# A change to a kernel

A Trainium2 kernel in Tile. Each change is traced through the code before it is run; then its result is given, and at the end why.

## The inputs

From the reference program:

~~~python
D_MODEL = 1024
BATCH = 1
SEQ = 256
DEPTH = 2
GRID_W = 64
CTX_LEN = 256
EPS = 1e-6
N_MOD = 6
SSD_HEADS = 16
SSD_HEAD_DIM = 64
SSD_INNER = SSD_HEADS * SSD_HEAD_DIM
SSD_GROUPS = 4
SSD_STATE = 128
SSD_CONV = 5
SSD_CHUNK = 128
SSD_BC = SSD_GROUPS * SSD_STATE
SSD_CONV_DIM = SSD_INNER + 2 * SSD_BC
SSD_STATE_COLS = SSD_CONV_DIM + 2 * SSD_HEADS
CF_CH = 1024
CF_KERNEL = 31
AB_IN = SSD_INNER + SSD_STATE_COLS + 2 * CF_CH
AB_OUT = SSD_INNER + CF_CH
HG_HEADS = 8
HG_DK = 128
HG_DV = D_MODEL // HG_HEADS
HG_KEY = HG_HEADS * HG_DK
HG_VAL = HG_HEADS * HG_DV
HG_CHUNK = 64
HG_IN = HG_KEY + 2 * HG_VAL + 2 * HG_KEY
N_EXPERTS = 16
N_EXPERT_GROUPS = 4
EXPERTS_PER_GROUP = N_EXPERTS // N_EXPERT_GROUPS
TOP_K = 2
D_EXPERT = 512
N_EVEN = (DEPTH + 1) // 2
N_ODD = DEPTH // 2
kernel_name = "hybrid_ssd_conformer_hgrn2_moe_dit"
~~~

The reference program's inputs, by name, type and shape:

~~~text
x: float32 [1, 256, 1024]
c: float32 [1, 1024]
ctx: float32 [1, 256, 1024]
c_ctx: float32 [1024]
mod_w: float32 [2, 1024, 6144]
mod_b: float32 [2, 6144]
norm_mix_g: float32 [2, 1024]
norm_ffn_g: float32 [2, 1024]
router_w: float32 [1024, 16]
router_b: float32 [16]
moe_w_gate: float32 [2, 16, 1024, 512]
moe_w_up: float32 [2, 16, 1024, 512]
moe_w_down: float32 [2, 16, 512, 1024]
ab_w_in: float32 [1, 1024, 5152]
ssd_conv_w: float32 [1, 5, 2048]
ssd_conv_b: float32 [1, 2048]
ssd_dt_bias: float32 [1, 2, 16]
ssd_a_log: float32 [1, 2, 16]
ssd_d: float32 [1, 16]
ssd_norm_g: float32 [1, 1024]
cf_dw_w: float32 [1, 31, 1024]
cf_dw_b: float32 [1, 1024]
cf_ln_g: float32 [1, 1024]
cf_ln_b: float32 [1, 1024]
ab_w_out: float32 [1, 2048, 1024]
hg_w_in: float32 [1, 1024, 5120]
hg_lb: float32 [2, 1024]
hg_norm_g: float32 [1, 128]
hg_w_out: float32 [1, 1024, 1024]
final_norm_g: float32 [1024]
~~~

## The kernel

This version passes the check below. Parts that the changes do not touch are left out, as marked.

~~~python
from contextlib import ExitStack
import concourse.bass as bass
import concourse.tile as tile
from concourse import mybir
F32 = mybir.dt.float32
BF16 = mybir.dt.bfloat16
F32R = mybir.dt.float32r
I32 = mybir.dt.int32
AF = mybir.ActivationFunctionType
ALU = mybir.AluOpType
AX = mybir.AxisListType
PSUM = bass.MemoryType.PSUM
DRAM = bass.MemoryType.DRAM
D = 1024
EPS = 1e-6
NH = 16
HP = 64
NEXP = 16
def bc(ap, shape):
    return ap.to_broadcast(shape)
# ... lines 21 to 34 left out
    def ring(self, tiles, last=None):
        self.rings.append((list(tiles), len(self.plan) if last is None else self.index[last] + 1))
        self.fill()
    def hold(self, held, fence=None):
        self.held, self.fence = held, fence
        self.fill()
    def until(self, key=None, fence=None):
        self.limit = 1 << 30 if key is None else self.index[key] + 1
        self.fence = fence
        self.fill()
# ... lines 45 to 62 left out
    def get(self, key):
        return self.tiles[key][0]
    def done(self, key):
        _, r, t = self.tiles.pop(key)
        r.append(t)
        self.fill()
def build(tc, I, out, dbg=None, stop=None, marks=None):
    nc = tc.nc
    ctx = ExitStack()
    def mark(label):
        if marks is not None:
            marks.append((label, int(nc.get_next_instruction_name()[2:])))
    PE, DV, SC, GP, SY = nc.tensor, nc.vector, nc.scalar, nc.gpsimd, nc.sync
# ... lines 76 to 79 left out
    def mm(o, l, r, start=True, stop=True):
        PE.matmul(o, l, r, start=start, stop=stop, skip_group_check=True)
    const = ctx.enter_context(tc.tile_pool(name="const", bufs=1))
    ringp = ctx.enter_context(tc.tile_pool(name="ringp", bufs=1))
    wp = ctx.enter_context(tc.tile_pool(name="wp", bufs=2))
    dram = ctx.enter_context(tc.tile_pool(name="dram", bufs=1, space=DRAM))
# ... lines 86 to 88 left out
    def ps_accn(i):
        return ps.tile([128, 512], F32, name=f"acc{i}", tag=f"acc{i}", bufs=1)
    def ps_acc():
        nacc[0] += 1
        return ps_accn(nacc[0] % 4)
    def ps_tr():
        return ps.tile([128, 512], F32, name="tr", tag="tr", bufs=2)
    def ps_y(shape=(128, 512)):
        return ps.tile(list(shape), F32, name="y", tag="y", bufs=2)
# ... lines 98 to 123 left out
        def done(self):
            self.free = True
# ... lines 126 to 159 left out
    TMP = Slots((lambda: wp.tile([128, 512], F32, name="tmp", tag="tmp", bufs=2), 2))
    S = Stream(nc)
# ... lines 162 to 168 left out
        for kh in range(2):
# ... lines 170 to 206 left out
        for hf in range(2):
# ... lines 208 to 212 left out
    moe_last = [("d", l, NEXP - 1, 1) for l in range(2)]
    def plan_hb(b):
        for kh in range(2):
            S.add(("hb", b, kh), rows(hw_in, 512 * kh, 4, 512 * b, 512))
    for hb in range(2):
# ... lines 218 to 225 left out
    for kh in range(2):
        plan_mod(1, 10 + kh)
        for hf in range(2):
            S.add(("ho", hf, kh), rows(hw_out, 512 * kh, 4, 512 * hf, 512))
    plan_moe(1)
    wbase = ctx.enter_context(tc.tile_pool(name="wbase", bufs=1))
    stack_m = ExitStack()
    mid = stack_m.enter_context(tc.tile_pool(name="mid", bufs=1))
# ... lines 234 to 242 left out
    S.ring([ringp.tile([128, 2048], F32, name=f"wring{i}") for i in range(3)])
# ... lines 244 to 251 left out
    def load_rows(name, ap, eng):
        n = ap.shape[0]
        where[name] = pos[0]
        o = 0
        while o < n:
            g, r = divmod(pos[0], 128)
            m = min(n - o, 128 - r)
            eng.dma_start(prow[r:r + m, g, :], ap[o:o + m])
            o += m
            pos[0] += m
    def chunks(ap):
        if len(ap.shape) == 1:
            return ap.rearrange("(k p) -> k p", p=128)
        return ap.rearrange("l (k p) -> (l k) p", p=128)
    jp = tmpc.tile([128, 128], I32, name="jp")
    GP.iota(jp, pattern=[[1, 128]], base=0, channel_multiplier=-1)
    load_rows("mod_b", chunks(I["mod_b"]), SC)
    load_rows("mix_g", chunks(I["norm_mix_g"]), SC)
    load_rows("ffn_g", chunks(I["norm_ffn_g"]), GP)
    load_rows("cf_w", chunks(I["cf_dw_w"][0]), GP)
    load_rows("cf_b", chunks(I["cf_dw_b"][0]), GP)
    load_rows("cf_lng", chunks(I["cf_ln_g"][0]), GP)
    load_rows("cf_lnb", chunks(I["cf_ln_b"][0]), GP)
    load_rows("sc_w", chunks(I["ssd_conv_w"][0]), GP)
# ... lines 276 to 281 stand in the diff
    dtb = const.tile([32, 1], F32, name="dtb")
    GP.dma_start(dtb, I["ssd_dt_bias"][0].rearrange("d (h o) -> (d h) o", o=1))
    def bcast_load(name, ap, n, eng=GP):
        t = const.tile([128, n], F32, name=name)
        eng.dma_start(t, bass.AP(tensor=ap.tensor, offset=ap.offset, ap=[[0, 128], [1, n]]))
# ... lines 287 to 295 left out
        DV.tensor_scalar(t, jp, 0.0, None, op0=op)
        return t
    ident = mask("ident", ALU.is_equal)
# ... lines 299 to 319 left out
    def par(name, i=0, n=1):
        o = where[name] + i
        return pcolf[:, o:o + n]
    modc = [const.tile([128, 48, 2], F32, name=f"modc{l}") for l in range(2)]
# ... lines 324 to 336 left out
        acc = ps_acc()
        for kh in range(2):
# ... lines 339 to 348 left out
    def mod_gain(dst, l, v, gname, k0=0, n=8):
# ... lines 350 to 352 left out
        for _ in row_bcast_steps(dst, col):
            pass
    def row_bcast_steps(dst, col):
        for hf in range(2):
# ... lines 357 to 367 left out
    class Pieces:
        def __init__(self):
            self.lst, self.ready, self.n, self.pos, self.held, self.bufs = [], {}, 0, 0, [], []
        def buffers(self, units, end=None):
            self.bufs.append(([(u[:, 0:1024], u[:, 1024:2048]) for u in units], end))
        def ahead(self):
            while self.n < len(self.lst):
                f = self.lst[self.n]
                r = next((r for r, end in self.bufs if r and (end is None or self.n < end)), None)
                key = getattr(f, "key", None)
# ... lines 378 to 386 left out
        def next(self, keep=False):
            if not keep:
                self.release()
            self.ahead()
            v, r, b = self.ready.pop(self.pos)
            self.pos += 1
            self.held.append((r, b))
# ... lines 394 to 400 stand in the diff
            if w.shape[1] == 8:
                v = w[:, :, 128 * i:128 * i + 128]
# ... lines 403 to 408 left out
        f.key = key
        return f
    mark("norm")
    def unit(pool, name, dt=F32):
        return pool.tile([128, 2048], dt, name=name, tag=name, bufs=1)
    def quarter(u, i):
        return u[i // 4][:, 512 * (i % 4):512 * (i % 4) + 512]
    um = [unit(mid, f"um{i}") for i in range(7)]
# ... lines 417 to 422 left out
    for t in range(4):
        ss = const.tile([128, 1], F32, name="ss", tag="ss", bufs=4)
        SC.activation(wp.tile([128, D], BF16, name="sqd", tag="tmp", bufs=2), xld[t], AF.Square, accum_out=ss)
        r = rstd_of(ss, D, "rst")
        DV.tensor_scalar(xld[t], xld[t], r, None, op0=ALU.mult)
# ... lines 428 to 432 left out
        tmp = wp.tile([128, 512], F32, name="tmp", tag="tmp", bufs=2)
# ... lines 434 to 439 left out
    for hf in range(2):
# ... lines 441 to 443 left out
        xT = [transposed(ps_acc() if j > 1 else ps_y(), 4 * hf + j) for j in range(4)]
# ... lines 445 to 462 left out
    def cm_gemm(acc, w, hh, hl, n=512, c0=0, step=lambda us: None):
# ... lines 464 to 476 left out
        return bass.AP(tensor=a.tensor, offset=a.offset, ap=[list(a.ap[0]), [79, 4], [1, 64]])
    US = Slots((lambda: eap.tile([128, UL], F32, name="u", tag="u", bufs=NU), NU))
    CA = Slots((lambda: eap.tile([128, 572], F32, name="ca", tag="ca", bufs=2), 2))
    SGS = Slots((lambda: eap.tile([128, 512], F32, name="sg", tag="sg", bufs=2), 2))
# ... lines 481 to 489 left out
        sg = sgs.ap
# ... lines 491 to 525 left out
        acc = ACC.main()
        cm_gemm(acc.ap, next_piece(), hh, hl, step=bg)
# ... lines 528 to 530 left out
        acc = slots.main()
        for kh in range(2):
# ... lines 533 to 571 left out
        for _ in range(3):
# ... lines 573 to 612 left out
        for hf in range(2):
            for kh in range(2):
                lst += [piece(("o", part, hf, kh), i, i == 1) for i in range(2)]
    def moe_pieces(l):
        def down(e):
            return [("d", l, e, hf) for hf in range(2)]
        n0 = len(lst)
        keys = []
        for e in range(NEXP):
            keys += [(n, l, e, kh) for n in "gu" for kh in range(2)] + (down(e - 1) if e else [])
        for key in keys + down(NEXP - 1):
# ... lines 624 to 630 stand in the diff
        lst += blk(4 + hb, (GP if hb else DV, GP)) + blk(6 + hb)
        lst += [piece(("hq", j), i, i == 1) for j in (2 * hb, 2 * hb + 1) for i in range(2)]
# ... lines 633 to 639 stand in the diff
    lbc = const.tile([128, 5, 8], F32, name="lbc")
    def lower_bounds():
        h0, h1 = par("hg_lb", 0, 8), par("hg_lb", 8, 8)
        DV.tensor_tensor(lbc[:, 0], h0, h1, op=ALU.max)
        DV.tensor_tensor(lbc[:, 1], h0, lbc[:, 0], op=ALU.subtract)
# ... lines 645 to 671 left out
        SC.activation(e, e, AF.Exp, scale=-1.0)
        yield
        DV.tensor_scalar(mx, xdt, 0.0, None, op0=ALU.max)
        DV.tensor_scalar(zz, e, 2.0, None, op0=ALU.add)
        DV.reciprocal(zz, zz)
        DV.tensor_tensor(zz, zz, e, op=ALU.mult)
        DV.tensor_tensor(z2, zz, zz, op=ALU.mult)
# ... lines 679 to 682 left out
        DV.scalar_tensor_tensor(rr, rr, 1.0, zz, op0=ALU.add, op1=ALU.mult)
# ... lines 684 to 709 left out
    def stile(name, shape, bufs=1, dt=F32):
        return sp.tile(list(shape), dt, name=name, tag=name, bufs=bufs)
    def heads(x):
        return x.rearrange("p c (b q) -> p (c b) q", q=64)
    def hb(x, d, t, h0=0, n=16):
# ... lines 715 to 717 left out
    XD, SEG, SCS = slots("xd", [128, 4, 64], 8), slots("seg", [128, 4, 128], 2), slots("sc", [128, 4, 128], 4)
    SB = [slots(f"sb{d}", [128, 4, 128], 1) for d in range(2)]
# ... lines 720 to 728 left out
        for name, d, t, src in (("b1", 1, 1, None), ("f0", 0, 0, None), ("f1", 0, 1, "f0"), ("b0", 1, 0, "b1"),
                                ("b3", 1, 3, "b0"), ("f2", 0, 2, "f1")):
# ... lines 731 to 795 left out
        sg = yield from SEG.take()
        SC.activation(sg.ap.rearrange("p h l -> p (h l)"), p.ap, AF.Exp)
        p.done()
        while t not in CB:
# ... lines 800 to 887 left out
    og = sto_.enter_context(tc.tile_pool(name="og", bufs=1))
    uo = [unit(og, f"uo{i}", F32R if i < 4 else F32) for i in range(5)]
    oh, ol = ([quarter(uo, 8 * j + c) for c in range(8)] for j in range(2))
# ... lines 891 to 905 left out
        SC.activation(oh[i], sz, AF.Copy, scale=par("ssd_g", i))
# ... lines 907 to 926 left out
        cm_task(lambda acc, i=i: begin(z_gate(i, acc)))
# ... lines 928 to 933 left out
    xp = ctx.enter_context(tc.tile_pool(name="xp", bufs=1, side="right"))
    X = xp.tile([128, 4, D], F32, name="X")
# ... lines 936 to 938 left out
    DV.tensor_reduce(esel, ident.rearrange("p (j i) -> p i j", i=32)[:, 0:16, :], axis=AX.X, op=ALU.add)
    rb2 = xp.tile([128, 2, 16], F32, name="rb2")
    ssq = xp.tile([128, 4, 2], F32, name="ssq")
    rs = xp.tile([128, 4], F32, name="rs")
    epsc = xp.tile([128, 2], F32, name="epsc")
# ... lines 944 to 949 stand in the diff
    LT = Slots()
    LT.kinds = SZ.kinds + YQ.kinds
# ... lines 952 to 958 stand in the diff
        GP.memset(wrg, 0.0)
        for i in sorted(set(streams)):
            DV.tensor_tensor(wrg[:, :, i, 0:16], wr, bc(A4[l][:, :, i:i + 1], [128, 8, 16]), op=ALU.mult)
# ... lines 962 to 970 left out
    def router_pair(X, streams, xg, pr, hf):
        ts, i = (2 * pr, 2 * pr + 1), streams[2 * pr]
        sl, last = slice(512 * hf, 512 * hf + 512), 2 * pr + 2 == len(streams)
# ... lines 974 to 1013 left out
        if hf:
# ... lines 1015 to 1020 left out
            for j, t in enumerate(ts):
                mm(RT["l"].ap[:, 16 * t:16 * t + 16], x.ap[:, 128 * j:128 * j + 128], esel)
            x.done()
            if not last:
# ... lines 1025 to 1031 stand in the diff
        if c < D:
            SC.activation(v[:, c:], v[:, c:], AF.Copy, scale=rs[:, t:t + 1])
# ... lines 1034 to 1040 stand in the diff
    DV.memset(lsel, 0.0)
    for j in range(4):
        DV.memset(lsel[32 * j:32 * j + 1, :], 1.0)
# ... lines 1044 to 1055 left out
        while None in co:
# ... lines 1057 to 1064 left out
        SC.activation(mus.ap, pb.ap, AF.Copy, scale=1.0 / D)
# ... lines 1066 to 1110 left out
    def until(f):
        n = 0
        while not f():
            step()
            n += 1
            assert n < 500
    def tm_block(lhs, nt, sink, parts=1):
        accs, pieces = {}, []
        for s in range(parts):
            ts = range(nt // parts * s, nt // parts * (s + 1))
            accs.update((t, ACC.main()) for t in ts)
            for j in range(4):
# ... lines 1123 to 1135 left out
                if s:
                    P.release(1)
                    P.ahead()
    begin(rows_m2())
    begin(layer_norm())
    for part in (0, 1):
# ... lines 1142 to 1148 stand in the diff
                m = m2r[1 if t < 2 else 0]
                x = OT.now()
                if part:
                    DV.tensor_tensor(x.ap, acc.ap, m[:, sl], op=ALU.mult)
# ... lines 1153 to 1181 left out
    BIG = 1024.0
# ... lines 1183 to 1185 left out
    iot = const.tile([128, 96], F32, name="iot")
    GP.iota(iot, pattern=[[1, 96]], base=1, channel_multiplier=0, allow_small_or_imprecise_dtypes=True)
    tokf = const.tile([128, 2, 4], F32, name="tokf")
    for i in range(2):
        GP.iota(tokf[:, i], pattern=[[256 >> i, 4]], base=-int(BIG), channel_multiplier=2 >> i,
                allow_small_or_imprecise_dtypes=True)
    def beats(dst, v):
        def upper(d):
            DV.tensor_tensor(dst[:, :, d:d + 5 * (3 - d) + 1:5], v[:, :, 0:4 - d], v[:, :, d:4], op=ALU.is_ge)
        def lower(d):
            DV.tensor_tensor(dst[:, :, 4 * d:4 * d + 5 * (3 - d) + 1:5], v[:, :, d:4], v[:, :, 0:4 - d], op=ALU.is_gt)
        for d in (1, 2, 3):
            upper(d)
        for d in (1, 2, 3):
# ... lines 1200 to 1234 stand in the diff
        RT["l"].done()
        for i in sorted(set(streams)):
            t0, n = streams.index(i), streams.count(i)
            DV.tensor_tensor(sco[:, t0:t0 + n], sco[:, t0:t0 + n], bc(rb2[:, i:i + 1], [128, n, 16]), op=ALU.add)
# ... lines 1239 to 1246 left out
        wn, o2, q = (mt(n, [128, nt, 16]) for n in ("wn", "o2", "q"))
        oo = mt("oo", [128, nt, 16], dt=BF16)
        DV.tensor_reduce(gs.rearrange("p t g -> p (t g)"), pr, axis=AX.X, op=ALU.max)
        beats(bt, sel4)
        beats(vb, gs)
        wins_of(wn.rearrange("p t e -> p (t e)"), bt.bitcast(F32))
        wins_of(gw.rearrange("p t g -> p (t g)"), vb)
        DV.tensor_scalar(gw, gw, 3.0, None, op0=ALU.is_equal)
# ... lines 1255 to 1279 stand in the diff
            oh = mt("oneh", [128, nt, CAP], dt=F32R)
            DV.tensor_tensor(oh, bc(iot[:, None, 0:CAP], [128, nt, CAP]), bc(rank, [128, nt, CAP]), op=ALU.is_equal)
            yield
            yield
            p = ps_tr()
            for t in range(nt):
                mm(p[0:CAP, 0:4], oh[:, t], col[:, t], t == 0, t == nt - 1)
# ... lines 1287 to 1295 stand in the diff
                                  in_offset=bass.IndirectOffsetOnAxis(ap=ig[:, :1], axis=0),
                                  bounds_check=T - 1, oob_is_err=False)
        def scatter(y, ir):
            n = GP.indirect_dma_start(out=yD[:, :], out_offset=bass.IndirectOffsetOnAxis(ap=ir[:, :1], axis=0),
                                      in_=y, in_offset=None, bounds_check=2 * T - 1, oob_is_err=False)
# ... lines 1301 to 1303 left out
        IR = {}
# ... lines 1305 to 1312 left out
        def stage_a(e):
            for r in slots(rv[:, :, 0:1, e].bitcast(F32), rv[:, :, 1:5, e]):
                if r is None:
                    yield
            ir, ig, ws = r
            IR[e] = (ir, ws)
            yield
            gather(xg[e % 2], ig)
            yield
# ... lines 1322 to 1326 left out
        def stage_b(e):
            hi, lo = (x.rearrange("p (k l) -> p k l", k=8) for x in xh[2 * (e % 2):2 * (e % 2) + 2])
            XT[e] = (hi, lo)
            pp = []
            for hf in range(2):
                p = ps_tr()
                for c in range(4):
                    k = 4 * hf + c
                    PE.transpose(p[:, CAP * c:CAP * c + CAP], xg[e % 2][:, 128 * k:128 * k + 128], ident[0:CAP, 0:CAP])
                yield
                split(p, hi, lo, slice(4 * hf, 4 * hf + 4))
            yield
        def gemm3(acc, lhs, k0, nk, last):
            for j in range(nk // 2):
                wh, wl = next_piece()
                for q in range(2):
                    k = k0 + 2 * j + q
                    a, b = lhs(k)
                    mm(acc[0:CAP], a, wh[:, q], k == 0, False)
                    mm(acc[0:CAP], a, wl[:, q], False, False)
                    mm(acc[0:CAP], b, wh[:, q], False, k == last)
# ... lines 1348 to 1356 stand in the diff
            SC.activation(s, ag[0:CAP], AF.Silu)
            DV.tensor_tensor(s, s, au[0:CAP], op=ALU.mult)
            for _ in range(5 if e < NEXP - 1 else 1):
                yield
            p = ps_tr()
            for c in range(4):
                PE.transpose(p[:, CAP * c:CAP * c + CAP], s[:, 128 * c:128 * c + 128], ident[0:CAP, 0:CAP])
            yield
            hi, lo = (x.rearrange("p (k l) -> p k l", k=4) for x in ah[2 * (e % 2):2 * (e % 2) + 2])
            split(p, hi, lo, slice(0, 4))
            HT[e] = (hi, lo)
            yield
# ... lines 1369 to 1378 left out
        def down(e):
            hi, lo = HT.pop(e)
            o = mt("yo", [CAP, D], 2)
            ir, ws = IR.pop(e)
# ... lines 1383 to 1389 left out
        def rows_m5():
            for i in sorted(set(streams)):
                for hf in range(2):
                    p = ps_tr()
                    for c in range(4):
                        k = 40 + 4 * hf + c
                        PE.transpose(p[:, 128 * c:128 * c + 128], bc(modc[l][:, k, i:i + 1], [128, 128]), ident)
# ... lines 1397 to 1411 stand in the diff
        run_all()
        begin(stage_a(1))
# ... lines 1414 to 1420 stand in the diff
            hi, lo = XT.pop(e)
            ag, au = ps_acc(), ps_acc()
            lhs = lambda k: (hi[:, k], lo[:, k])
            for _ in gemm3(ag, lhs, 0, 8, 7):
                pass
# ... lines 1426 to 1430 left out
            begin(stage_d(e, ag, au))
            if e:
                for _ in down(e - 1):
                    pass
        run_all()
# ... lines 1436 to 1443 stand in the diff
        nw = [0]
        most = nc.values_load(cnti[0:1, 0:1], min_val=0, max_val=T)
        with tc.If(most > CAP):
            rvD = dram.tile([128, nt * 5, 16], F32, name=f"rvD{l}")
            SY.dma_start(rvD[:, :, :], rv.bitcast(F32).rearrange("p t i e -> p (t i) e"))
            with tc.For_i(0, NEXP, 1) as e:
                col, colr = mt("col", [128, nt, 5]), mt("colr", [128, nt, 4], dt=F32R)
                SY.dma_start(col.rearrange("p t (i o) -> p (t i) o", o=1), rvD[:, :, bass.ds(e, 1)])
                DV.tensor_copy(colr, col[:, :, 1:5])
                def weights(w, r0, n, c0, wd):
                    nw[0] += 1
                    t = ow[nw[0] % 2]
                    src = I[w][l][bass.ds(e, 1), r0:r0 + 128 * n, c0:c0 + wd]
                    SY.dma_start(t, src.rearrange("o (k p) c -> p (o k) c", p=128))
                    return t
                for b in range(1, NB):
# ... lines 1460 to 1462 left out
                    xT = mem["ow"][2][:, 0:8 * CAP].rearrange("p (k l) -> p k l", k=8)
# ... lines 1464 to 1469 left out
                    gu = []
# ... lines 1471 to 1495 left out
    def combine(units, yD, X, streams):
        yt = []
        for t in range(len(streams)):
            y = units[t].rearrange("p (k d) -> p k d", k=2)
            SY.dma_start(y, yD[256 * t:256 * t + 256, :].rearrange("(p k) d -> p k d", k=2))
            yt.append(y)
        S.until()
        for t, y in enumerate(yt):
            a, b = slice(0, 640), slice(640, D)
            GP.tensor_tensor(y[:, 0, b], y[:, 0, b], y[:, 1, b], op=ALU.add)
            DV.tensor_tensor(y[:, 0, a], y[:, 0, a], y[:, 1, a], op=ALU.add)
            DV.tensor_tensor(y[:, 0, a], y[:, 0, a], RT["g", streams[t]][:, a], op=ALU.mult)
            DV.tensor_tensor(y[:, 0, b], y[:, 0, b], RT["g", streams[t]][:, b], op=ALU.mult)
            yield
            DV.tensor_tensor(X[:, t], X[:, t], y[:, 0], op=ALU.add)
            yield y[:, 0]
    def root(x):
        ss, r = (const.tile([128, 1], F32, name=n, tag=n, bufs=4) for n in ("ss", "rt"))
        SC.activation(wp.tile([128, D], BF16, name="sqd", tag="tmp", bufs=2), x, AF.Square, accum_out=ss)
        SC.activation(r, ss, AF.Sqrt, scale=1.0 / D, bias=epsc[:, 0:1])
        return r
    stg = ExitStack()
    hp = stg.enter_context(tc.tile_pool(name="hp", bufs=1, side="right"))
    masks = hp.tile([128, 904], F32, name="masks", tag="masks", bufs=1)
# ... lines 1520 to 1543 left out
    def mods_beside():
        for b in range(8, 9):
            mod_task(1, b)
        for _ in range(4):
# ... lines 1548 to 1554 stand in the diff
    stack_m.close()
    mark("norm1")
    hw = stg.enter_context(tc.tile_pool(name="hw", bufs=1))
    def hwt(name, shape, bufs=1, dt=F32):
        return hw.tile(list(shape), dt, name=name, tag=name, bufs=bufs)
    def fl(x):
        return x.rearrange("p h d -> p (h d)")
    hu = [unit(hw, f"hu{i}") for i in range(8)]
# ... lines 1563 to 1567 left out
    hc = stg.enter_context(tc.tile_pool(name="hc", bufs=1, side="right"))
# ... lines 1569 to 1573 left out
    def half_in(s):
        gain, shift = A1[1], modc[1][:, 0:8, :]
        i = 1 - s
        for kk in range(4):
# ... lines 1578 to 1583 left out
            tmp = wp.tile([128, 512], F32, name="tmp", tag="tmp", bufs=2)
# ... lines 1585 to 1642 left out
        pc = []
# ... lines 1644 to 1748 left out
        c0, c1 = (0, 1) if d == 0 else (1, 0)
# ... lines 1750 to 1762 left out
        pk = yield from k_transposed(a)
# ... lines 1764 to 1782 left out
        pk = yield from k_transposed(b)
# ... lines 1784 to 1810 left out
    def readout(hb):
        while (hb, 1, 0) not in odone or (hb, 1, 1) not in odone:
            yield
        ss = hwt("ss8", [128, 2, 4], 2)
# ... lines 1815 to 1836 left out
        for _ in range(3):
            yield
        pp = []
        for i in range(3):
# ... lines 1841 to 1846 left out
            if i:
                for j in range(2):
# ... lines 1849 to 1852 left out
                    SC.activation(hv, pv, AF.Copy)
                    DV.tensor_tensor(lv, pv, hv.bitcast(F32), op=ALU.subtract)
# ... lines 1855 to 1861 stand in the diff
    for t in range(4):
        next(cb)
        if 1 <= t < 3:
            scaled(t - 1, r[t - 1])
        xn.append(next(cb))
# ... lines 1867 to 1879 left out
    for hb in range(2):
# ... lines 1881 to 1933 left out
    S.ring([hc.tile([128, 2048], F32, name=f"hr{i}", tag=f"hc{i}", bufs=1) for i in "hl"], last=moe_last[1])
    mod_task(1, 9)
    for hf in range(2):
        g = [FS.main() for _ in range(2)]
        def raw(a, acc, g=g, hf=hf):
# ... lines 1939 to 1953 left out
    tw = stw.enter_context(tc.tile_pool(name="tw", bufs=1, side="right"))
    hwt2 = lambda name, shape, bufs=1, dt=F32: tw.tile(list(shape), dt, name=name, tag=name, bufs=bufs)
    mark("out1")
    xg_hu = [hu[3][:, D * t:D * t + D] for t in range(2)]
# ... lines 1958 to 1964 left out
    def out_add(hf, a):
        sl = slice(512 * hf, 512 * hf + 512)
        tmp = quarter(hu, 9 + a)
# ... lines 1968 to 1977 left out
    for kh in range(2):
        mod_task(1, 10 + kh, PS)
        P.ahead()
# ... lines 1981 to 1987 stand in the diff
                for a in range(2):
                    for q in range(2):
                        k = 4 * kh + 2 * i + q
# ... lines 1991 to 1994 left out
                    if kh and i:
                        pend.append(lambda hf=hf, a=a: out_add(hf, a))
# ... lines 1997 to 2003 stand in the diff
    if stop == "mix1":
# ... lines 2005 to 2029 stand in the diff
        "moe_w_gate", "moe_w_up", "moe_w_down", "ab_w_in", "ssd_conv_w", "ssd_conv_b", "ssd_dt_bias",
        "ssd_a_log", "ssd_d", "ssd_norm_g", "cf_dw_w", "cf_dw_b", "cf_ln_g", "cf_ln_b", "ab_w_out",
        "hg_w_in", "hg_lb", "hg_norm_g", "hg_w_out", "final_norm_g"]
_OUTS = [((1, 256, 1024), "float32")]
def kernel(**inputs):
# ... lines 2035 to 2045 left out
    shape, dtype = _OUTS[0]
# ... lines 2047 to 2051 left out
~~~

## The check

Each version is built for the chip and then run in the instruction-level simulator with its race detector on. The run must end, and the outputs must be finite and agree with the reference within bounds. A version can fail by a data race, a semaphore race, a deadlock, NaN or inf, wrong values, a read of memory that it has not written, or a refusal by the build. The simulator fills memory that was never written with NaN and refuses most reads of bytes that still belong to an earlier tile. Tile gives a tile its slot at its first write; tiles of one tag take their slots in the order in which the code first writes them, while other ready work may be reordered; a deadlock over slots is found when the kernel is built.

## Change 1, to the kernel above

~~~diff
--- before.py
+++ after.py
@@ -276,6 +276,7 @@
     load_rows("sc_b", chunks(I["ssd_conv_b"][0]), GP)
     load_rows("ssd_g", chunks(I["ssd_norm_g"][0]), GP)
     load_rows("hg_lb", chunks(I["hg_lb"]), GP)
+    load_rows("fin_g", chunks(I["final_norm_g"]), GP)
     npar = pos[0]
     wdt = const.tile([128, 8, 32], F32, name="wdt")
     GP.dma_start(wdt, rows(w_in, 0, 8, DT0, 32))
@@ -394,7 +395,7 @@
             return v
     P = Pieces()
     next_piece = P.next
-    P.buffers([wbase.tile([128, 2048], F32R, name=f"wb{i}") for i in range(2)])
+    P.buffers([wbase.tile([128, 2048], F32R, name=f"wb{i}", tag=f"wb{i}", bufs=1) for i in range(2)])
     def piece(key, i, last, **kw):
         def f(buf):
             w = S.get(key)
@@ -624,7 +625,7 @@
             for i in range(2):
                 lst.append(piece(key, i, i == 1, eng=GP if (len(lst) - n0) % 4 == 3 else DV))
         return len(lst)
-    moe_end = [moe_pieces(0)]
+    moe_end = moe_pieces(0)
     def blk(b, engs=(GP, GP)):
         return [piece(("hb", b, kh), i, i == 1, eng=engs[i]) for kh in range(2) for i in range(2)]
     for hb in range(2):
@@ -633,7 +634,6 @@
         lst += blk(8 + hb)
     lst += blk(2) + blk(3)
     lst += [piece(("ho", hf, kh), i, i == 1, eng=(GP, DV)[i]) for kh in range(2) for hf in range(2) for i in range(2)]
-    moe_end.append(moe_pieces(1))
     dtT = e1.tile([32, 512], F32, name="dtT")
     sm5 = mid.tile([128, 5, 2, 4, 16], F32, name="sm5", tag="sm5", bufs=1)
     dt, la, eac, dte_, dec = (sm5[:, i] for i in range(5))
@@ -944,6 +944,7 @@
     DV.memset(epsc, EPS)
     rrp = ctx.enter_context(tc.tile_pool(name="rr", bufs=1, side="right"))
     rows_g, rows_s = (rrp.tile([128, 2 * D], F32, name=f"rows_{n}") for n in "gs")
+    hD = dram.tile([512, D], F32, name="hD")
     RT = {(n, i): x[:, D * i:D * i + D] for n, x in (("g", rows_g), ("s", rows_s)) for i in range(2)}
     xg_um = [um[6 - 3 * (t // 2)][:, D * (t % 2):D * (t % 2) + D] for t in range(4)]
     uc = [unit(mid, f"um{i}", F32R) for i in (0, 1, 2, 5)]
@@ -952,7 +953,6 @@
     ANY = Slots()
     ANY.kinds = ACC.kinds + TRS.kinds
     def router_pre(l, streams, pool):
-        RT["hD"] = dram.tile([512 >> l, D], F32, name=f"hD{l}")
         RT.pop("rows", None)
         wrg = RT["w"] = pool.tile([128, 8, 2, 32], F32, name="wrg")
         RT["sqd"] = pool.tile([128, 512], BF16, name="sqd")
@@ -1025,7 +1025,7 @@
                 while "rows" not in RT:
                     yield
                 for j, t in enumerate(ts):
-                    moe_row(xg, t, i, D - D * j)
+                    moe_row_out(xg, t, i, D - D * j)
                 S.ring([um[6]], last=moe_last[0])
     def moe_row(xg, t, i, c):
         v, s_ = xg[t], RT["s", i]
@@ -1034,7 +1034,9 @@
             GP.tensor_tensor(v[:, c:], v[:, c:], s_[:, c:], op=ALU.add)
         if c:
             DV.scalar_tensor_tensor(v[:, 0:c], v[:, 0:c], rs[:, t:t + 1], s_[:, 0:c], op0=ALU.mult, op1=ALU.add)
-        SY.dma_start(RT["hD"][128 * t:128 * t + 128, :], v)
+    def moe_row_out(xg, t, i, c):
+        moe_row(xg, t, i, c)
+        SY.dma_start(hD[128 * t:128 * t + 128, :], xg[t])
     stack_o = ExitStack()
     op_ = stack_o.enter_context(tc.tile_pool(name="op", bufs=1, side="right"))
     lsel = const.tile([128, 128], F32, name="lsel")
@@ -1142,7 +1144,7 @@
         o_h, o_l = ((oh, ol), (fh, fl_))[part]
         if part:
             until(lambda: len(fl_) == 8)
-            P.buffers([unit(og, "uo4", F32R), unit(mid, "um4", F32R)], end=moe_end[0])
+            P.buffers([unit(og, "uo4", F32R), unit(mid, "um4", F32R)], end=moe_end)
         for hf in range(2):
             sl = slice(512 * hf, 512 * hf + 512)
             def add(t, acc, part=part, hf=hf, sl=sl):
@@ -1200,35 +1202,9 @@
             lower(d)
     def wins_of(dst, b):
         DV.tensor_reduce(dst, b.rearrange("p n (j i) -> p (n j) i", i=4), axis=AX.X, op=ALU.add)
-    def moe(l, X, streams, mem, beside=None, then=None):
+    def route(streams, mt, bt, rv, vb, rows, ps_small):
         nt = len(streams)
-        T = 128 * nt
-        CAP = 96 if nt == 4 else 64
-        NB = -(-T // CAP)
-        mark(f"rout{l}")
-        hD = RT["hD"]
-        yD = dram.tile([2 * T, D], F32, name=f"yD{l}")
-        st = ExitStack()
-        mp = st.enter_context(tc.tile_pool(name=f"mp{l}", bufs=1, side="right"))
-        def mt(name, shape, bufs=1, dt=F32):
-            return mp.tile(list(shape), dt, name=name, tag=name, bufs=bufs)
-        bt, rv = mem.get("small") or (mt("bt", [128, 64 * nt], dt=F32R), mt("rv", [128, 80 * nt], dt=F32R))
         bt = bt.rearrange("p (a b) -> p a b", b=16)
-        rv = rv.rearrange("p (t i e) -> p t i e", t=nt, i=5)
-        vb = mt("vb", [128, nt, 16])
-        GP.memset(vb, 0.0)
-        GP.tensor_copy(bt.rearrange("p (q n) b -> p q n b", q=4), bc(vb[:, None], [128, 4, nt, 16]))
-        for t in range(nt):
-            GP.tensor_copy(rv[:, t, 2, :], bc(tokf[:, 1, t:t + 1], [128, 16]))
-        xg = [mem["xg"][0:CAP, D * i:D * i + D] for i in range(2)]
-        hs = mem["rows"]
-        moe_row(hs, nt - 2, streams[-1], D)
-        moe_row(hs, nt - 1, streams[-1], 512 if nt == 2 else 0)
-        if nt > 2:
-            S.hold(False)
-            S.ring([rows_s], last=("hb", 4, 1))
-            S.hold(True)
-            S.until(moe_last[l])
         e16 = lambda x: x.rearrange("p (t e) -> p t e", e=16)
         sco, sel = mt("sco", [128, nt, 16]), mt("sel", [128, nt, 16])
         DV.tensor_tensor(sco, e16(RT["l"].ap[:, 0:16 * nt]), bc(rs[:, 0:nt, None], [128, nt, 16]), op=ALU.mult)
@@ -1255,25 +1231,63 @@
         og = bc(gw.rearrange("p t g -> p (t g)")[:, :, None], [128, 4 * nt, 4])
         f4 = lambda x: x.rearrange("p t (g j) -> p (t g) j", j=4)
         DV.scalar_tensor_tensor(f4(oo), f4(wn), 2.0, og, op0=ALU.is_ge, op1=ALU.mult)
-        pk = ps_acc()
+        pk = ps_small()
         fl = lambda x: x.rearrange("p t e -> p (t e)")
         mm(pk[:, 0:16 * nt], mSUb, fl(oo), True, False)
         for t in range(nt - 1):
             n = nt - 1 - t
             mm(pk[:, 16 * (t + 1):16 * nt], onesb, fl(oo)[:, 0:16 * n], False, t == nt - 2)
-        pc = ps_acc()
+        pc = ps_small()
         for t in range(nt):
             mm(pc[:, 0:16], onesb, oo[:, t], t == 0, t == nt - 1)
         DV.tensor_tensor(q, sco, oo, op=ALU.mult)
         wt = mt("wt", [128, nt])
         DV.tensor_reduce(wt, q, axis=AX.X, op=ALU.add)
-        DV.scalar_tensor_tensor(f4(o2), f4(wn), 2.0, og, op0=ALU.is_equal, op1=ALU.mult)
+        if rows:
+            DV.scalar_tensor_tensor(f4(o2), f4(wn), 2.0, og, op0=ALU.is_equal, op1=ALU.mult)
         DV.reciprocal(wt, wt)
-        DV.tensor_tensor(rv[:, :, 1, :], o2, bc(tokf[:, 0, 0:nt, None], [128, nt, 16]), op=ALU.add)
+        if rows:
+            DV.tensor_tensor(rv[:, :, 4, :], o2, bc(tokf[:, 0, 0:nt, None], [128, nt, 16]), op=ALU.add)
         DV.tensor_tensor(q, q, bc(wt[:, :, None], [128, nt, 16]), op=ALU.mult)
-        DV.tensor_copy(rv[:, :, 3, :], q)
-        DV.tensor_tensor(rv[:, :, 4, :], q, rv[:, :, 3, :].bitcast(F32), op=ALU.subtract)
+        DV.tensor_copy(rv[:, :, 2, :], q)
+        DV.tensor_tensor(rv[:, :, 3, :], q, rv[:, :, 2, :].bitcast(F32), op=ALU.subtract)
         DV.scalar_tensor_tensor(rv[:, :, 0, :], e16(pk[:, 0:16 * nt]), 1.0, oo, op0=ALU.add, op1=ALU.mult)
+        return pc
+    def routing_tiles(nt, mt, bt, rv):
+        vb = mt("vb", [128, nt, 16])
+        GP.memset(vb, 0.0)
+        GP.tensor_copy(bt.rearrange("p (q n b) -> p q n b", q=4, b=16), bc(vb[:, None], [128, 4, nt, 16]))
+        for t in range(nt):
+            GP.tensor_copy(rv[:, t, 1, :], bc(tokf[:, 1, t:t + 1], [128, 16]))
+        return vb
+    def largest(mt, pc):
+        cnt, cnti = mt("cnt", [128, 1]), mt("cnti", [128, 1], dt=I32)
+        DV.tensor_reduce(cnt, pc[:, 0:16], axis=AX.X, op=ALU.max)
+        DV.tensor_copy(cnti, cnt)
+        return cnti
+    def moe(l, X, streams, mem, beside, then):
+        nt = len(streams)
+        T = 128 * nt
+        CAP = 96
+        NB = -(-T // CAP)
+        mark(f"rout{l}")
+        yD = dram.tile([2 * T, D], F32, name=f"yD{l}")
+        st = ExitStack()
+        mp = st.enter_context(tc.tile_pool(name=f"mp{l}", bufs=1, side="right"))
+        def mt(name, shape, bufs=1, dt=F32):
+            return mp.tile(list(shape), dt, name=name, tag=name, bufs=bufs)
+        bt, rv = mem["small"]
+        rv = rv.rearrange("p (t i e) -> p t i e", t=nt, i=5)
+        vb = routing_tiles(nt, mt, bt, rv)
+        xg = [mem["xg"][0:CAP, D * i:D * i + D] for i in range(2)]
+        hs = mem["rows"]
+        moe_row_out(hs, nt - 2, streams[-1], D)
+        moe_row_out(hs, nt - 1, streams[-1], 0)
+        S.hold(False)
+        S.ring([rows_s], last=("hb", 4, 1))
+        S.hold(True)
+        S.until(moe_last[l])
+        pc = route(streams, mt, bt, rv, vb, True, ps_acc)
         mark(f"exp{l}")
         scat = []
         def slots(rank, col):
@@ -1287,9 +1301,9 @@
             yield
             ir, ig = mt("ir", [CAP, 1], 6, I32), mt("ig", [CAP, 1], 4, I32)
             ws = mt("ws", [CAP, 1], 6)
-            DV.tensor_scalar(ig, p[0:CAP, 1:2], BIG, None, op0=ALU.add)
-            DV.tensor_scalar(ir, p[0:CAP, 0:1], BIG, None, op0=ALU.add)
-            DV.tensor_reduce(ws, p[0:CAP, 2:4], axis=AX.X, op=ALU.add)
+            DV.tensor_scalar(ig, p[0:CAP, 0:1], BIG, None, op0=ALU.add)
+            DV.tensor_scalar(ir, p[0:CAP, 3:4], BIG, None, op0=ALU.add)
+            DV.tensor_reduce(ws, p[0:CAP, 1:3], axis=AX.X, op=ALU.add)
             yield ir, ig, ws
         def gather(x, ig):
             GP.indirect_dma_start(out=x, out_offset=None, in_=hD[:, :],
@@ -1348,9 +1362,9 @@
                 step()
                 yield
         HT = {}
-        ah = list(mem["ah"]) + [mt(f"ah{i}", [128, 4 * CAP], dt=F32R) for i in range(4 - len(mem["ah"]))]
+        ah = list(mem["ah"]) + [mt(f"ah{i}", [128, 4 * CAP], dt=F32R) for i in range(2)]
         def sgt():
-            return mem["sg"][0:CAP] if "sg" in mem else mt("sg", [CAP, 512])
+            return mt("sg", [CAP, 512])
         def stage_d(e, ag, au):
             yield
             s = sgt()
@@ -1397,15 +1411,11 @@
                     SC.activation(RT["g", i][:, 512 * hf:512 * hf + 512], p, AF.Copy)
                     yield
                     yield
-        cnt = mt("cnt", [128, 1])
-        cnti = mt("cnti", [128, 1], dt=I32)
         begin(stage_a(0))
         run_all()
         S.hold(False, lambda t: GP.memset(t[:, 0:1], 0.0))
         S.ring(mem["ring"](), last=moe_last[l])
-        DV.tensor_reduce(cnt, pc[:, 0:16], axis=AX.X, op=ALU.max)
-        DV.tensor_copy(cnti, cnt)
-        P.buffers(mem["mw"], end=moe_end[l])
+        cnti = largest(mt, pc)
         P.ahead()
         xh = mem["xh"]()
         begin(stage_b(0))
@@ -1414,7 +1424,7 @@
         run_all()
         begin(stage_a(2))
         for e in range(NEXP):
-            if beside and e == NEXP - 5:
+            if e == NEXP - 5:
                 begin(beside())
             if e == NEXP - 3:
                 begin(rows_m5())
@@ -1436,8 +1446,7 @@
         for _ in down(NEXP - 1):
             pass
         run_all()
-        if then:
-            then()
+        then()
         P.release()
         mark(f"comb{l}")
         ow = [u.rearrange("p (k c) -> p k c", k=4) for u in mem["ow"][0:2]]
@@ -1548,7 +1557,7 @@
             step()
     S.ring([rows_g], last=("u", 0, NEXP - 5, 1))
     sm = mid.tile([128, 640], F32R, name="sm", tag="sm5", bufs=1)
-    yD = moe(0, X, [1, 1, 0, 0], {"until": {13: ("mod", 1, 8, 1)}, "mw": [], "xg": um[3], "rows": xg_um, "ow": uo[0:4], "ring": lambda: [unit(mid, f"um{i}") for i in range(2)],
+    yD = moe(0, X, [1, 1, 0, 0], {"until": {13: ("mod", 1, 8, 1)}, "xg": um[3], "rows": xg_um, "ow": uo[0:4], "ring": lambda: [unit(mid, f"um{i}") for i in range(2)],
                                   "small": (sm[:, 0:256], sm[:, 256:576]), "ah": [u[:, 1536:1920] for u in uc[2:4]],
                                   "xh": lambda: [u[:, 768 * i:768 * i + 768] for u in uc[2:4] for i in range(2)]}, hg_consts, mods_beside)
     sto_.close()
@@ -1855,7 +1864,7 @@
                 pp[i - 1].done()
             yield
         tail["t", hb] = True
-    P.buffers([unit(hw, f"hu{i}", F32R) for i in (8, 9)], end=moe_end[0] + 4)
+    P.buffers([unit(hw, f"hu{i}", F32R) for i in (8, 9)], end=moe_end + 4)
     SC.activation(epsc[:, 1:2], epsc[:, 0:1], AF.Sqrt)
     cb = combine(hu[0:4], yD, X, [1, 1, 0, 0])
     r = []
@@ -1981,7 +1990,7 @@
         until(lambda: ("t", kh) in tail)
         if kh:
             rest_hu()
-            S.ring(hu[9:], last=moe_last[1])
+            S.ring([unit(hw, f"hu{i}") for i in range(2)] + hu[9:], last=moe_last[1])
         for hf in range(2):
             for i in range(2):
                 wh, wl = next_piece()
@@ -1997,7 +2006,6 @@
                 step()
                 rest_hu()
     drain()
-    S.hold(True)
     P.release()
     stw.close()
     dump("Xmix1", X[:, 2:4])
@@ -2005,25 +2013,225 @@
         stg.close()
         ctx.close()
         return
-    S.ring([rows_g], last=("u", 1, NEXP - 5, 1))
-    yD = moe(1, X[:, 2:4], [0, 0], {"until": {}, "mw": [unit(hw, f"hu{i}", F32R) for i in range(2)], "sg": hp.tile([128, 904], F32, name="sg1", tag="masks", bufs=1)[:, 0:512], "ring": lambda: [rows_s], "xg": hu[3], "rows": xg_hu,
-                                    "ow": hu[4:8], "ah": [],
-                                    "xh": lambda: (lambda u: [quarter(u, i) for i in range(4)])([unit(hw, "hu2", F32R)])})
-    fg = RT["g", 1]
-    GP.dma_start(fg, bass.AP(tensor=I["final_norm_g"].tensor, offset=I["final_norm_g"].offset, ap=[[0, 128], [1, D]]))
+    T, CAP = 256, 64
+    mark("rout1")
+    st = ExitStack()
+    mp = st.enter_context(tc.tile_pool(name="mp1", bufs=1, side="right"))
+    def mt(name, shape, bufs=1, dt=F32):
+        return mp.tile(list(shape), dt, name=name, tag=name, bufs=bufs)
+    XL = X[:, 2:4]
+    bt, rv = mt("bt", [128, 128], dt=F32R), mt("rv", [128, 2, 4, 16], dt=F32R)
+    vb = routing_tiles(2, mt, bt, rv)
+    S.ring([rows_g] + [unit(hw, "hu2")], last=moe_last[1])
+    for t in range(2):
+        moe_row(xg_hu, t, 0, D if t else 512)
+    S.ring([rows_s] + [unit(wbase, f"wb{i}") for i in range(2)], last=moe_last[1])
+    res = [[ps_accn(2 * t + hf) for hf in range(2)] for t in range(2)]
+    pc = route([0, 0], mt, bt, rv, vb, False, ps_tr)
+    for t in range(2):
+        for hf in range(2):
+            mm(res[t][hf], ident, XL[:, t, 512 * hf:512 * hf + 512], True, False)
+    mark("exp1")
+    h = [xg_hu[t].rearrange("p (k c) -> p k c", k=8) for t in range(2)]
+    itok = mt("itok", [128, T])
+    GP.iota(itok, pattern=[[1, T]], base=0, channel_multiplier=0, allow_small_or_imprecise_dtypes=True)
+    gh = mt("gh", [128, 512])
+    fg = mt("fg", [128, D])
+    cnti = largest(mt, pc)
+    live1 = []
+    def begin1(g):
+        live1.append(g)
+        next(g, None)
+    def step1():
+        for g in list(live1):
+            if next(g, live1) is live1:
+                live1.remove(g)
+    def run1():
+        while live1:
+            step1()
+    def slots1(rank, col):
+        oh = mt("oneh", [128, 2, 2, CAP], 3, F32R)
+        DV.tensor_tensor(oh, bc(iot[:, None, None, 0:CAP], [128, 2, 2, CAP]), bc(rank[:, :, :, None], [128, 2, 2, CAP]),
+                         op=ALU.is_equal)
+        yield
+        p = ps_tr()
+        for t in range(2):
+            mm(p[:, 0:4], oh[:, t].rearrange("p c l -> p (c l)"), col[:, t], t == 0, t == 1)
+        yield
+        tw = mt("tw", [128, 2], 3)
+        DV.tensor_scalar(tw[:, 0:1], p[:, 1:2], BIG, None, op0=ALU.add)
+        DV.tensor_reduce(tw[:, 1:2], p[:, 2:4], axis=AX.X, op=ALU.add)
+        back = mt("back", [128, T], 4)
+        DV.tensor_scalar(back, itok, tw[:, 0:1], tw[:, 1:2], op0=ALU.is_equal, op1=ALU.mult)
+        yield oh, back
+    def gather1(oh):
+        x = mt("xT", [128, 8, CAP], 2)
+        p = ps_tr()
+        for k in range(8):
+            for t in range(2):
+                mm(p[:, CAP * k:CAP * k + CAP], h[t][:, k], oh[:, t, 0].bitcast(F32), k == 0 and t == 0, t == 1)
+            if k == 3:
+                yield
+        yield
+        SC.activation(x.rearrange("p k l -> p (k l)"), p, AF.Copy)
+        yield x
+    def hidden_half(acc, x, w, kh, o):
+        for k in range(4):
+            for c in range(2):
+                mm(acc[CAP * c:CAP * c + CAP, o:o + 256], x[:, 4 * kh + k], w[:, k, 256 * c:256 * c + 256],
+                   kh == 0 and k == 0, kh == 1 and k == 3)
+            if k % 2:
+                yield
+    def hidden(acc):
+        s_ = mt("sg", [128, 256], 2)
+        SC.activation(s_, acc[:, 0:256], AF.Silu)
+        DV.tensor_tensor(s_, s_, acc[:, 256:512], op=ALU.mult)
+        yield
+        yield
+        p = ps_tr()
+        for j in range(2):
+            PE.transpose(p[:, 128 * j:128 * j + 128], s_[:, 128 * j:128 * j + 128], ident)
+        yield
+        a = mt("hT", [128, 2, 2, CAP], 2)
+        SC.activation(a.rearrange("p j c l -> p (j c l)"), p[:, 0:256], AF.Copy)
+        yield a
+    def down1(a, w):
+        y = ps_tr()
+        for k in range(4):
+            for hf in range(2):
+                mm(y[CAP * hf:CAP * hf + CAP], a[:, k % 2, k // 2], w[hf][:, k], k == 0, k == 3)
+            if k % 2:
+                yield
+        yield
+        o = mt("yo", [128, 512], 2)
+        DV.tensor_tensor(o, y, gh, op=ALU.mult)
+        yield o
+    def add1(o, back, last):
+        for t in range(2):
+            for hf in range(2):
+                sl = slice(CAP * hf, CAP * hf + CAP)
+                mm(res[t][hf], back[sl, 128 * t:128 * t + 128], o[sl], False, last)
+    OH, BACK, XT1, HT1 = {}, {}, {}, {}
+    def value(g, put):
+        for v in g:
+            if v is None:
+                yield
+            else:
+                put(v)
+    def stage_a(e):
+        yield from value(slots1(rv[:, :, 0:1, e].bitcast(F32), rv[:, :, :, e]), lambda v: OH.update({e: v[0]}) or BACK.update({e: v[1]}))
+    def stage_b(e):
+        yield from value(gather1(OH.pop(e)), lambda v: XT1.update({e: v}))
+    def stage_d(e, acc):
+        yield
+        yield from value(hidden(acc), lambda v: HT1.update({e: v}))
+    def stage_e(e, a):
+        keys = [("d", 1, e, hf) for hf in range(2)]
+        g = down1(a, [S.get(k) for k in keys])
+        n = 0
+        for v in g:
+            n += 1
+            if n == 3:
+                for k in keys:
+                    S.done(k)
+            if v is None:
+                yield
+        for _ in range(2 if e < NEXP - 1 else 0):
+            yield
+        add1(v, BACK.pop(e), e == NEXP - 1)
+    def rows_on(dst, col):
+        for hf in range(2):
+            p = ps_tr()
+            for c in range(4):
+                PE.transpose(p[:, 128 * c:128 * c + 128], bc(col(4 * hf + c), [128, 128]), ident)
+            yield
+            dst(hf, p)
+            yield
+    begin1(stage_a(0))
+    run1()
+    begin1(stage_b(0))
+    begin1(stage_a(1))
+    run1()
+    begin1(rows_on(lambda hf, p: SC.activation(gh[CAP * hf:CAP * hf + CAP], p[CAP * hf:CAP * hf + CAP], AF.Copy),
+                   lambda c: modc[1][:, 40 + c, 0:1]))
+    begin1(stage_a(2))
+    for e in range(NEXP):
+        if e == 8:
+            begin1(rows_on(lambda hf, p: SC.activation(fg[:, 512 * hf:512 * hf + 512], p, AF.Copy),
+                           lambda c: par("fin_g", c)))
+        while e not in XT1:
+            step1()
+        x, acc = XT1.pop(e), ps_y()
+        for i, n in enumerate("gu"):
+            for kh in range(2):
+                key = (n, 1, e, kh)
+                for _ in hidden_half(acc, x, S.get(key), kh, 256 * i):
+                    step1()
+                S.done(key)
+                if i and not kh and e + 1 < NEXP:
+                    begin1(stage_b(e + 1))
+                if i and kh and e + 3 < NEXP:
+                    begin1(stage_a(e + 3))
+        begin1(stage_d(e, acc))
+        if e:
+            while e - 1 not in HT1:
+                step1()
+            begin1(stage_e(e - 1, HT1.pop(e - 1)))
+            for _ in range(3):
+                step1()
+    while NEXP - 1 not in HT1:
+        step1()
+    SC.activation(epsc[:, 1:2], epsc[:, 0:1], AF.Sqrt)
+    begin1(stage_e(NEXP - 1, HT1.pop(NEXP - 1)))
+    run1()
     mark("comb1")
-    cb = combine(hu[4:6], yD, X[:, 2:4], [0, 0])
-    r, o = [], []
-    for t in range(3):
-        if t < 2:
-            next(cb)
-        if t:
-            DV.reciprocal(r[t - 1], r[t - 1])
-            DV.scalar_tensor_tensor(o[t - 1], X[:, 1 + t], r[t - 1], fg, op0=ALU.mult, op1=ALU.mult)
-            SY.dma_start(out[0, 128 * t - 128:128 * t, :], o[t - 1])
-        if t < 2:
-            o.append(next(cb))
-            r.append(root(X[:, 2 + t]))
+    ow = [hu[4 + i].rearrange("p (k c) -> p k c", k=4) for i in range(2)]
+    nw = [0]
+    most = nc.values_load(cnti[0:1, 0:1], min_val=0, max_val=T)
+    with tc.If(most > CAP):
+        rvD = dram.tile([128, 8, 16], F32, name="rvD1")
+        SY.dma_start(rvD[:, :, :], rv.bitcast(F32).rearrange("p t i e -> p (t i) e"))
+        with tc.For_i(0, NEXP, 1) as e:
+            col, colr = mt("col", [128, 2, 4]), mt("colr", [128, 2, 4], dt=F32R)
+            SY.dma_start(col.rearrange("p t (i o) -> p (t i) o", o=1), rvD[:, :, bass.ds(e, 1)])
+            DV.tensor_copy(colr, col)
+            def weights(w, r0, c0):
+                nw[0] += 1
+                t = ow[nw[0] % 2]
+                src = I[w][1][bass.ds(e, 1), r0:r0 + 512, c0:c0 + 512]
+                SY.dma_start(t, src.rearrange("o (k p) c -> p (o k) c", p=128))
+                return t
+            for b in range(1, T // CAP):
+                DV.tensor_scalar(col[:, :, 0], col[:, :, 0], -float(CAP), None, op0=ALU.add)
+                *_, (oh, back) = slots1(col[:, :, 0:1], colr)
+                *_, x = gather1(oh)
+                acc = ps_y()
+                for i, w in enumerate(("moe_w_gate", "moe_w_up")):
+                    for kh in range(2):
+                        for _ in hidden_half(acc, x, weights(w, 512 * kh, 0), kh, 256 * i):
+                            pass
+                *_, a = hidden(acc)
+                *_, o = down1(a, [weights("moe_w_down", 0, 512 * hf) for hf in range(2)])
+                add1(o, back, True)
+    ss, r = mt("fss", [128, 2, 2]), mt("fr", [128, 2])
+    junk = mt("junk", [128, 512], dt=BF16)
+    for t in range(2):
+        for hf in range(2):
+            SC.activation(junk, res[t][hf], AF.Square, accum_out=ss[:, t, hf:hf + 1])
+    for t in range(2):
+        DV.tensor_scalar(r[:, t:t + 1], ss[:, t, 0:1], 1.0 / D, EPS, op0=ALU.mult, op1=ALU.add)
+        SC.activation(r[:, t:t + 1], ss[:, t, 1:2], AF.Sqrt, scale=1.0 / D, bias=r[:, t:t + 1])
+        DV.reciprocal(r[:, t:t + 1], r[:, t:t + 1])
+        for hf in range(2):
+            sl = slice(512 * hf, 512 * hf + 512)
+            o = XL[:, t, sl]
+            if hf:
+                SC.activation(o, res[t][hf], AF.Copy, scale=r[:, t:t + 1])
+                GP.tensor_tensor(o, o, fg[:, sl], op=ALU.mult)
+            else:
+                DV.scalar_tensor_tensor(o, res[t][hf], r[:, t:t + 1], fg[:, sl], op0=ALU.mult, op1=ALU.mult)
+            (SC if hf else SY).dma_start(out[0, 128 * t:128 * t + 128, sl], o)
+    st.close()
     stg.close()
     ctx.close()
 _INS = ["x", "c", "ctx", "c_ctx", "mod_w", "mod_b", "norm_mix_g", "norm_ffn_g", "router_w", "router_b",
~~~

### Trace

1. The diff by hunk.
- `load_rows("fin_g", ...)`: 8 more rows in `prow`, `npar` grows by 8.
- `wb{i}` get tags and `bufs=1`, so `unit(wbase, f"wb{i}")` shares their slots.
- `moe_end` becomes a scalar; layer 1 expert pieces leave `lst`.
- One `hD` [512, D]; `moe_row` splits from `moe_row_out`.
- `route`, `routing_tiles`, `largest` are factored out; `rv` columns become rank 0, token 1, weights 2 and 3, row 4.
- `moe` serves layer 0 only; `slots` reads new columns of `p`.
- Rings gain `hu0`, `hu1`, `hu2`, `wb0`, `wb1`; `S.hold(True)` goes.
- New layer 1: `res` on tags `acc0..3`, `tr` and `y` (2 slots each), pool `mp1`, one-hot gather, PSUM accumulation, final norm.

2. Layer 0 columns. `col` is `rv[:, :, 1:5, e]`, so `p` holds token, weight high, weight low, row. `ig` reads `0:1`, `ws` sums `1:3`, `ir` reads `3:4`. The writers agree: token into `rv[:, t, 1, :]`, `q` into 2 and 3, row into 4. `bt` from `sm[:, 0:256]` is 4·4·16, which fits the rearrange. The gather's `hD` now resolves to the outer tile.

3. Layer 1 columns. `col` is `rv[:, :, :, e]`, shape [128, 2, 4]; `p[:, 1:2]` is the token and `p[:, 2:4]` the weights. `tokf[:, 1]` has pattern [[128, 4]], multiplier 1, so it holds 128t + p − 1024; adding `BIG` gives 0..255, the range of `itok`. An empty slot gives 1024, which matches nothing, so that row of `back` is 0. `rows` is False, so index 4 is never touched.

4. Shapes. `oh[:, t]` flattens to 128 columns, two copies of 64 slots, so `back` is the same on both partition halves. `hidden_half` puts hidden 256c + n on partitions 64c + slot. The transpose of block j gives `a[p, j, c, l]` = hidden 256c + 128j + p. `down1` reads `a[:, k % 2, k // 2]`: for k = 0..3 the offsets are 0, 128, 256, 384, which match weight rows 128k. `gh[64hf:64hf+64]` takes gate columns 512hf onward, as `y` is laid out.

5. Written-bits. The Trainium skill, PSUM — Partial Sum Buffer, states that a first matmul clears the bits of the whole bank on the quadrants it writes, and that a later matmul overwrites where the bit is clear.
- `gather1`: only k = 0, t = 0 starts; each later k overwrites at t = 0 and adds at t = 1.
- `hidden_half`: c = 0 and c = 1 use quadrants 0–1 and 2–3. The up projection's start clears the gate's bits after the gate sum is finished; the data stays.
- `res`: seeded by `mm(res[t][hf], ident, XL[...], True, False)`, each alone in its bank, then only added to.

6. Which row tiles write which bank in `add1`? The line is `mm(res[t][hf], back[sl, 128 * t:128 * t + 128], o[sl], False, last)` with `sl` at partitions 0:64 for hf = 0 and 64:128 for hf = 1. The same page warns that two row tiles must not write one bank at once. Here hf = 0 goes to `acc0`/`acc2` and hf = 1 to `acc1`/`acc3`, so each bank sees one row tile from `add1`. The seed uses all 128 rows, and the vector writes that build `back` and `o` lie between. `hidden_half` and `down1` differ in column tile only.

7. Do two `tr` slots suffice? A deadlock can arise if a tile is first written, in code order, before the readers of both tiles that hold the slots, on the same in-order engine chain. Start: `pk`, `pc` take both slots; `route` reads `pk`, `largest` reads `pc`, both before `begin1(stage_a(0))`. Lifetimes, in resumptions from first write to last read: `slots1` 1, `rows_on` 1, `hidden` 1, `gather1` 2 (first write in `begin1`), `down1` 3 counting from `begin1` (k 0–1 at begin, k 2–3 at step 1, bare `yield` at step 2, the multiply at step 3).

8. Trip e = 0. `live1` holds `rows_on` (tile R0 already written) and `stage_a(2)`. Each `hidden_half` gives 2 steps, 8 per expert. s1: R0 read; A2 written. s2: R1 written into R0's slot; A2 read. s3: R1 read. After s6 `gather1(1)` writes G; s8 reads it. After s8 `stage_a(3)` and `stage_d(0)` begin with no `tr` write. At most two tiles are live.

9. Trip e = 1. s1: A3 written; Silu of `acc` 0. s2: A3 read. s3: H0 written. s4: H0 read, `HT1[0]` set. G2 spans s6 to s8. Then `stage_a(4)`, `stage_d(1)`, `stage_e(0)` begin: Y0 written at once. Extra step 1: A4 written (live: Y0, A4); Silu. Step 2: A4 read. Step 3: list order is `stage_a`, `stage_d`, `stage_e`, so H1 is written before Y0's multiply. Sequence: Y0, A4, H1. A4's slot is free after its vector reads in step 2, and the scheduler allocates from a free pool, so H1 takes it. Two tiles are live, not three.

10. Trip e = 8. `rows_on` begins after step 3 of trip 7: Y6 has been read, H7 is unread. R0 takes Y6's slot. s1: H7 read, R0 read. s2: R1; s3: read. `add1` for expert 6 comes at s2 or s3 and uses no `tr`. Last trip: no `stage_a` or `stage_b`; Y14 and H15 are the two live tiles, then Y15 follows H15's copy.

11. SBUF tags. `oneh` (3): `oh(e+3)` is written after s8 of trip e, when `oh(e+1)` was consumed at s6–s7; e+2 and e+3 are live. `back` (4): `back(e+3)` is written in step 2 after trip e, while e−1..e+2 are live; `add1(e−1)` is traced about three steps into trip e+1. That makes five tiles, e−1..e+3, on four slots?

12. Following it. `DV.tensor_scalar(back, ...)` for e+3 needs the slot of `back(e−1)`, released by `add1(e−1)`. That matmul needs `o` from `DV.tensor_tensor(o, y, gh, ...)`, traced at step 3, after the write of `back(e+3)` at step 2. For e = 1: `back` 0, 1, 2 exist before or in trip 0, `back` 3 in s2 of trip 1, `back` 4 in step 2 after it; `add1(0)` is later. So the count is five. Is it a cycle? By data the multiply of `o(0)` depends on `y` and `gh` only, not on `back(4)`; but both are vector instructions, and if that engine keeps the written order, the multiply stands behind the held write. H1 needs A4's slot or Y0's; A4 is read by the `tw` lines only (the `back` line reads `tw`), so it frees regardless. The shortage forms no cycle by data alone, but it does form one if the vector engine keeps the written order.

13. Overflow branch. `col` is lowered by 64 per block; two `weights` tiles alternate on `hu[4]`, `hu[5]`, and the two down halves get different tiles. `add1` adds into `res`, which stays live across `tc.If`; how the builder treats that is not stated in the Trainium skill.

14. Tail. `ss` has four accumulated columns, each written once; r = sqrt(ss1/D + ss0/D + EPS), then reciprocal. GpSimd touches only `o` and `fg` in SBUF. `XL` is overwritten after the seeds read it, which Tile tracks.

15. Left out. The shape of `prow`, the form of `S.get` tiles for expert keys, and the ring fill logic are not printed. `mp1` grows by roughly 25 KiB per partition, and the total cannot be formed.

16. Weighing. No printed line gives a certain fault. The riskiest place is the fifth `back` tile on four slots: `DV.tensor_tensor(o, y, gh, op=ALU.mult)` has no data dependency on it, but is written after it on the same engine. Unprinted space and ring logic leave a refusal or deadlock possible. A pass is expected.

Verdict before the run: it passes the check (chance of passing: 66 in 100).

### Result

The version was refused by the build.

~~~text
ValueError: Not enough space for pool "mp1" with 29.375 kb per partition, max_allocated=0 in MemoryType.SB. There was 16.84375 kb per partition left
  Pool allocated at kernel.py:2019
  line 2257, in kernel: build(tc, args, out)
  line 2236, in build: ctx.close()
~~~

## Trying a fix

The build refuses pool "mp1": it asks 29.375 KiB per partition where 16.84375 are left, a lack of 12.53125. Step 15 guessed 25 and could not form the total. In KiB, the new tiles of layer 1 take: `back` 4, `xT` 4, `yo` 4, `fg` 4, `oneh` 3, `gh` 2, `sg` 2, `hT` 2, `itok` 1, `junk` 1. That makes 27; the small routing tiles make up the rest. The change meanwhile hands `hu0` and `hu1`, 8 KiB each, to the weight ring. A repair has to find over 12.5 KiB without new memory. Those two units hold `xT` and `yo`, and `fg`, `gh` and `sg`, exactly 16 KiB. The kernel before the change already replaced them after the mixer. `back` has five live tiles on four slots, as step 11 counts; it gets a fifth.

~~~diff
--- before.py
+++ after.py
@@ -1991,5 +1991,5 @@
         if kh:
             rest_hu()
-            S.ring([unit(hw, f"hu{i}") for i in range(2)] + hu[9:], last=moe_last[1])
+            S.ring(hu[9:], last=moe_last[1])
         for hf in range(2):
             for i in range(2):
@@ -2036,6 +2036,13 @@
     itok = mt("itok", [128, T])
     GP.iota(itok, pattern=[[1, T]], base=0, channel_multiplier=0, allow_small_or_imprecise_dtypes=True)
-    gh = mt("gh", [128, 512])
-    fg = mt("fg", [128, D])
+    su = [unit(hw, f"hu{i}") for i in range(2)]
+    def turns(views):
+        while True:
+            yield from views
+    xts = turns([quarter(su, i).rearrange("p (k l) -> p k l", k=8) for i in range(2)])
+    yos = turns([quarter(su, 2 + i) for i in range(2)])
+    fg = su[1][:, 0:D]
+    gh = quarter(su, 6)
+    sgs1 = turns([su[1][:, 1536 + 256 * i:1792 + 256 * i] for i in range(2)])
     cnti = largest(mt, pc)
     live1 = []
@@ -2062,9 +2069,9 @@
         DV.tensor_scalar(tw[:, 0:1], p[:, 1:2], BIG, None, op0=ALU.add)
         DV.tensor_reduce(tw[:, 1:2], p[:, 2:4], axis=AX.X, op=ALU.add)
-        back = mt("back", [128, T], 4)
+        back = mt("back", [128, T], 5)
         DV.tensor_scalar(back, itok, tw[:, 0:1], tw[:, 1:2], op0=ALU.is_equal, op1=ALU.mult)
         yield oh, back
     def gather1(oh):
-        x = mt("xT", [128, 8, CAP], 2)
+        x = next(xts)
         p = ps_tr()
         for k in range(8):
@@ -2084,5 +2091,5 @@
                 yield
     def hidden(acc):
-        s_ = mt("sg", [128, 256], 2)
+        s_ = next(sgs1)
         SC.activation(s_, acc[:, 0:256], AF.Silu)
         DV.tensor_tensor(s_, s_, acc[:, 256:512], op=ALU.mult)
@@ -2104,5 +2111,5 @@
                 yield
         yield
-        o = mt("yo", [128, 512], 2)
+        o = next(yos)
         DV.tensor_tensor(o, y, gh, op=ALU.mult)
         yield o
~~~

`mp1` sheds 16 KiB and gains 1, so it needs 14.375 KiB of the 16.84375 left. Each view is written in full before it is read, and its next write comes in code order after its last reader, so two turns suffice. The ring loses two tiles, and several printed ones remain. The unprinted ring logic, the `tr` slots and the accumulation across `tc.If` were hidden by the refusal and may still fail. Chance of passing: 57 in 100.

The patched version passed the check.

The run confirms that `mp1` now fits and that the ring suffices without `hu0` and `hu1`; the patched version was not run on a chip. The patch cures the fault for the check, since the pool's demand itself falls. It gives up two weight buffers that the change had added to the ring. The fifth `back` slot was never run apart from the rest.

## Why change 1 failed

The message gives the rule that a pool must fit in the SBUF left for it. Each tag in the pool costs its size times `bufs`, and the sum of the tiles agrees with the message. Before the change, layer 1 borrowed much of its memory through `mem`: `xh` lay on `hu2`, and `sg1` took over `tag="masks"`, so its pool did not have to hold those buffers.

On a chip. The build refuses this version, so no program exists and nothing reaches a chip.

The trace in hindsight. Step 15 set the matter aside: "`mp1` grows by roughly 25 KiB per partition, and the total cannot be formed." The printed `mt` lines sum to 29.125 KiB, with each tile rounded up to 32 bytes, and a lower bound on the pools still open could be formed. In KiB: `wring` 24, `wb` 16, `X` 16, `rows_g` and `rows_s` 16, `tmp` 4, `hu0` to `hu9` 80, the two `hr` tiles 16, `masks` 3.53, and `wdt`, `modc`, `lsel` and `iot` 2.63. That is 178.16, or about 207.28 with `mp1`. The Trainium skill, SBUF — State Buffer, gives about 208 KiB usable, so under 1 KiB remained for every tile not counted. Step 16 should have ranked a refusal first.

Step 11 places `add1(e−1)` about three steps into trip e+1; it is traced at the second. Its count of five `back` tiles still holds. No run reached them on four slots, so what step 12 says of the shortage stays untested.

To carry over. When a change adds tiles to a pool, sum size times `bufs` for every tag in it and add the printed pools open beside it. A lower bound that already reaches nearly all of the usable SBUF points to a refusal.
